# Thinning the semaphore waits of the expert loop on the tensor, vector and scalar engines, and moving the zero fill of the output staging tile onto the semaphore of its copies

A Trainium2 kernel in raw Bass, reviewed for correctness before it was run.

## The reference

~~~python
import math, functools
import jax, jax.numpy as jnp
from jax import lax
import numpy as np
D_MODEL = 1024
BATCH = 1
SEQ = 256
DEPTH = 1
CHUNK = 64
DN_HEADS = 8
DN_HEAD_DIM = 64
DN_WIDTH = DN_HEADS * DN_HEAD_DIM
CONV_WIDTH = 4
POOL_GROUPS = 4
POOL_WINDOWS = (2, 4, 8, 16)
POOL_WIDTH = D_MODEL // 2
POOL_GROUP_DIM = POOL_WIDTH // POOL_GROUPS
N_BRANCH = 2
IN_WIDTH = 3 * DN_WIDTH + DN_WIDTH + 2 * DN_HEADS + POOL_WIDTH + N_BRANCH * D_MODEL
N_EXPERTS = 32
TOP_K = 4
D_FF = D_MODEL
SWIGLU_LIMIT = 7.0
SWIGLU_ALPHA = 1.702
NORM_EPS = 1e-6
kernel_name = "hybrid_deltanet_pool_moe_block"
def rms_norm(x, g):
    xf = x.astype(jnp.float32)
    y = xf * lax.rsqrt(jnp.mean(xf * xf, axis=-1, keepdims=True) + NORM_EPS)
    return (y * g.astype(jnp.float32)).astype(x.dtype)
def l2_normalize(t):
    return t * lax.rsqrt(jnp.sum(t * t, axis=-1, keepdims=True) + NORM_EPS)
def causal_depthwise_conv(u, w):
    K = w.shape[0]
    L = u.shape[1]
    up = jnp.pad(u, ((0, 0), (K - 1, 0), (0, 0)))
    return sum(up[:, j:j + L] * w[j] for j in range(K))
def chunked_gated_delta_rule(q, k, v, beta, g):
    B, H, L, dk = q.shape
    dv = v.shape[-1]
    n = L // CHUNK
    rs = lambda t: t.reshape(B, H, n, CHUNK, *t.shape[3:])
    q, k, v, beta, g = rs(q), rs(k), rs(v), rs(beta), rs(g)
    G = jnp.cumsum(g, axis=-1)
    causal = jnp.tril(jnp.ones((CHUNK, CHUNK), dtype=bool))
    strict = jnp.tril(jnp.ones((CHUNK, CHUNK), dtype=bool), -1)
    decay = jnp.exp(jnp.where(causal, G[..., :, None] - G[..., None, :], -jnp.inf))
    kk = jnp.einsum('bhncd,bhned->bhnce', k, k)
    A = jnp.where(strict, beta[..., :, None] * kk * decay, 0.0)
    eye = jnp.eye(CHUNK, dtype=jnp.float32)
    T = lax.linalg.triangular_solve(eye + A, jnp.broadcast_to(eye, A.shape),
                                    left_side=True, lower=True)
    eG = jnp.exp(G)
    W = jnp.einsum('bhnce,bhned->bhncd', T, k * (beta * eG)[..., None])
    U = jnp.einsum('bhnce,bhned->bhncd', T, v * beta[..., None])
    qk = jnp.einsum('bhncd,bhned->bhnce', q, k) * decay
    qg = q * eG[..., None]
    kd = k * jnp.exp(G[..., -1:] - G)[..., None]
    glast = jnp.exp(G[..., -1])
    def step(S, inp):
        Wc, Uc, qkc, qgc, kdc, gc = inp
        v_new = Uc - jnp.einsum('bhcd,bhdv->bhcv', Wc, S)
        o = jnp.einsum('bhcd,bhdv->bhcv', qgc, S) + jnp.einsum('bhce,bhev->bhcv', qkc, v_new)
        S = S * gc[..., None, None] + jnp.einsum('bhcd,bhcv->bhdv', kdc, v_new)
        return S, o
    xs = tuple(jnp.moveaxis(t, 2, 0) for t in (W, U, qk, qg, kd, glast))
    S0 = jnp.zeros((B, H, dk, dv), jnp.float32)
    _, o = lax.scan(step, S0, xs)
    return jnp.moveaxis(o, 0, 2).reshape(B, H, L, dv)
def trailing_mean(u, w):
    L = u.shape[1]
    cs = jnp.cumsum(u.astype(jnp.float32), axis=1)
    cs = jnp.pad(cs, ((0, 0), (w, 0), (0, 0)))
    window_sum = cs[:, w:] - cs[:, :L]
    count = jnp.minimum(jnp.arange(L) + 1, w).astype(jnp.float32)
    return (window_sum / count[None, :, None]).astype(u.dtype)
def multiscale_pool(u, pool_w, pool_scale):
    B, L, _ = u.shape
    ug = u.reshape(B, L, POOL_GROUPS, POOL_GROUP_DIM)
    pooled = jnp.stack([trailing_mean(ug[:, :, i], POOL_WINDOWS[i]) for i in range(POOL_GROUPS)],
                       axis=2) - ug
    y = jnp.einsum('blgc,gcd->blgd', pooled, pool_w)
    return y.reshape(B, L, POOL_WIDTH) * pool_scale
def moe_ffn(h, w_router, b_router, w_gate_up, b_gate_up, w_down, b_down):
    B, L, D = h.shape
    t = h.reshape(B * L, D)
    logits = (t @ w_router + b_router).astype(jnp.float32)
    top_v, top_i = lax.top_k(logits, TOP_K)
    top_w = jax.nn.softmax(top_v, axis=-1)
    comb = jnp.sum(jax.nn.one_hot(top_i, N_EXPERTS, dtype=jnp.float32) * top_w[..., None],
                   axis=1).astype(h.dtype)
    y = jnp.zeros_like(t)
    for e in range(N_EXPERTS):
        gu = t @ w_gate_up[e] + b_gate_up[e]
        gate, up = gu[:, :D_FF], gu[:, D_FF:]
        gate = jnp.minimum(gate, SWIGLU_LIMIT)
        up = jnp.clip(up, -SWIGLU_LIMIT, SWIGLU_LIMIT)
        act = gate * jax.nn.sigmoid(SWIGLU_ALPHA * gate) * (up + 1.0)
        y = y + comb[:, e:e + 1] * (act @ w_down[e] + b_down[e])
    return y.reshape(B, L, D)
def setup_inputs(seed: int = 0) -> dict:
    key = jax.random.key(seed)
    ks = jax.random.split(key, 24)
    f32 = jnp.float32
    nrm = lambda k, shape, s: jax.random.normal(k, shape, f32) * s
    dt = jnp.exp(jax.random.uniform(ks[4], (DEPTH, DN_HEADS), f32,
                                    math.log(1e-3), math.log(1e-1)))
    return {
        "x": jax.random.normal(ks[0], (BATCH, SEQ, D_MODEL), f32),
        "g_mix": 1.0 + nrm(ks[1], (DEPTH, D_MODEL), 0.02),
        "w_in": nrm(ks[2], (DEPTH, D_MODEL, IN_WIDTH), D_MODEL ** -0.5),
        "conv_w": nrm(ks[3], (DEPTH, CONV_WIDTH, 3 * DN_WIDTH), CONV_WIDTH ** -0.5),
        "a_log": jnp.log(jax.random.uniform(ks[5], (DEPTH, DN_HEADS), f32, 1.0, 16.0)),
        "dt_bias": dt + jnp.log(-jnp.expm1(-dt)),
        "dn_norm": 1.0 + nrm(ks[6], (DEPTH, DN_HEAD_DIM), 0.02),
        "w_up_a": nrm(ks[7], (DEPTH, DN_WIDTH, D_MODEL), DN_WIDTH ** -0.5),
        "pool_w": nrm(ks[8], (DEPTH, POOL_GROUPS, POOL_GROUP_DIM, POOL_GROUP_DIM), POOL_GROUP_DIM ** -0.5),
        "pool_scale": 1.0 + nrm(ks[9], (DEPTH, POOL_WIDTH), 0.02),
        "w_up_b": nrm(ks[10], (DEPTH, POOL_WIDTH, D_MODEL), POOL_WIDTH ** -0.5),
        "w_out": nrm(ks[11], (DEPTH, D_MODEL, D_MODEL), D_MODEL ** -0.5),
        "g_ffn": 1.0 + nrm(ks[12], (DEPTH, D_MODEL), 0.02),
        "w_router": nrm(ks[13], (DEPTH, D_MODEL, N_EXPERTS), D_MODEL ** -0.5),
        "b_router": nrm(ks[14], (DEPTH, N_EXPERTS), 0.01),
        "w_gate_up": nrm(ks[15], (DEPTH, N_EXPERTS, D_MODEL, 2 * D_FF), D_MODEL ** -0.5),
        "b_gate_up": nrm(ks[16], (DEPTH, N_EXPERTS, 2 * D_FF), 0.01),
        "w_down": nrm(ks[17], (DEPTH, N_EXPERTS, D_FF, D_MODEL), D_FF ** -0.5),
        "b_down": nrm(ks[18], (DEPTH, N_EXPERTS, D_MODEL), 0.01),
        "g_final": 1.0 + nrm(ks[19], (D_MODEL,), 0.02),
    }
def reference(x, g_mix, w_in, conv_w, a_log, dt_bias, dn_norm, w_up_a, pool_w, pool_scale,
              w_up_b, w_out, g_ffn, w_router, b_router, w_gate_up, b_gate_up, w_down, b_down,
              g_final):
    f32 = jnp.float32
    B, L, D = x.shape
    sizes = [3 * DN_WIDTH, DN_WIDTH, DN_HEADS, DN_HEADS, POOL_WIDTH]
    split_idx = [int(s) for s in np.cumsum(sizes)]
    for l in range(DEPTH):
        h = rms_norm(x, g_mix[l])
        p = h @ w_in[l]
        qkv, z, b_raw, a_raw, u, gates = jnp.split(p, split_idx, axis=-1)
        qkv = jax.nn.silu(causal_depthwise_conv(qkv, conv_w[l]))
        q, k, v = jnp.split(qkv, 3, axis=-1)
        heads = lambda t: t.reshape(B, L, DN_HEADS, DN_HEAD_DIM).transpose(0, 2, 1, 3).astype(f32)
        q = l2_normalize(heads(q)) * (DN_HEAD_DIM ** -0.5)
        k = l2_normalize(heads(k))
        v = heads(v)
        beta = jax.nn.sigmoid(b_raw.astype(f32)).transpose(0, 2, 1)
        g = (-jnp.exp(a_log[l].astype(f32))
             * jax.nn.softplus(a_raw.astype(f32) + dt_bias[l].astype(f32))).transpose(0, 2, 1)
        o = chunked_gated_delta_rule(q, k, v, beta, g).transpose(0, 2, 1, 3)
        o = rms_norm(o, dn_norm[l]) * jax.nn.silu(z.reshape(B, L, DN_HEADS, DN_HEAD_DIM).astype(f32))
        y_a = o.reshape(B, L, DN_WIDTH).astype(x.dtype) @ w_up_a[l]
        y_b = multiscale_pool(u, pool_w[l], pool_scale[l]) @ w_up_b[l]
        gate_a, gate_b = jnp.split(jax.nn.sigmoid(gates), N_BRANCH, axis=-1)
        x = x + (gate_a * y_a + gate_b * y_b) @ w_out[l]
        x = x + moe_ffn(rms_norm(x, g_ffn[l]), w_router[l], b_router[l], w_gate_up[l],
                        b_gate_up[l], w_down[l], b_down[l])
    return rms_norm(x, g_final)
_drawn_inputs = setup_inputs
def setup_inputs(seed=0):
    import zlib
    import numpy as np
    out = dict(_drawn_inputs(seed))
    spreads = {}
    factors = {'dn_norm': 2.827,
     'b_gate_up': 8.0,
     'b_down': 24.017,
     'g_final': 23.0,
     'pool_scale': 3.717,
     'b_router': 3.071}
    for name, (base, spread) in spreads.items():
        noise = np.random.default_rng([zlib.crc32(name.encode()), seed]).standard_normal(out[name].shape)
        drawn = base * np.exp(spread * noise) if base else spread * noise
        out[name] = __import__('jax').numpy.asarray(drawn.astype(out[name].dtype))
    for name, factor in factors.items():
        out[name] = (out[name] * factor).astype(out[name].dtype)
    return out
~~~

## The kernel before

This version passed the check below.

Parts that the change does not touch are left out, as marked.

~~~python
from contextlib import ExitStack
import concourse.bass as bass
import numpy as np
from concourse import mybir
F32 = mybir.dt.float32
I32 = mybir.dt.int32
ALU = mybir.AluOpType
ACT = mybir.ActivationFunctionType
AX = mybir.AxisListType
P = 128
D = 1024
L = 256
TT = L // P
KD = D // P
HEADS, HD = 8, 64
HP = HEADS // 2
C = 64
NCH = L // C
SLOTS = HP * NCH
HALF = SLOTS // 2
DN = HEADS * HD
TAPS = 4
POOLS = (2, 4, 8, 16)
UPAD = 16
E = 32
TOP_K = 4
F = D
LIMIT, ALPHA = 7.0, 1.702
EPS = 1e-6
CAP = 64
ROUNDS = L // CAP
UNIT = 2 * D
GU_UNITS = KD
WD_UNITS = F // P // 2
LEVELS = (2, 4, 8, 16, 32)
# ... lines 36 to 41 left out
NCONST = _at
# ... lines 43 to 47 left out
NPARAM = _at
MARK, GONE = -3.2e38, -3.3e38
# ... lines 50 to 76 left out
GROUPS = ([("k", K0), ("k", K0 + 256), ("q", Q0), ("q", Q0 + 256), ("v", V0), ("v", V0 + 256),
           ("u", U0), ("u", U0 + 256), ("z", Z0), ("z", Z0 + 256)]
          + [("gb", GB0 + 256 * i) for i in range(4)] + [("ga", GA0 + 256 * i) for i in range(4)])
W_SLOTS = 2
WUSE = ([("in", g) for g in range(14)] + [("pool", 0), ("pool", 1)] + [("ub", i) for i in range(4)]
        + [("in", g) for g in range(14, 18)] + [("ua", i) for i in range(4)]
        + [("wo", i) for i in range(4)])
W_ON_DVE = ("ub", "ua", "wo")
# ... lines 85 to 88 left out
JOBS = ([(n, h) for n in ("KT", "VT", "KK", "KQ", "AT") for h in (0, 1)]
# ... lines 90 to 96 left out
JOB = {j: n for n, j in enumerate(JOBS)}
# ... lines 98 to 135 left out
ORDER = schedule()
# ... lines 137 to 140 left out
def build_program(nc, x, consts, params, w_in, pool_w, w_up_a, w_up_b, w_out, w_router,
                  w_gate_up, b_gate_up, w_down, b_down, g_final, out):
    with ExitStack() as ctx:
        def sb(name, shape, dt=F32):
            return ctx.enter_context(nc.sbuf_tensor(name, shape, dt))
        def sem(name):
            return ctx.enter_context(nc.semaphore(name))
        ps = ctx.enter_context(nc.psum_tensor("ps", [P, 8, 512], F32))
        ring = sb("ring", [P, GU_UNITS + WD_UNITS, UNIT])
        cst = sb("cst", [P, NCONST])
        par = sb("par", [P, NPARAM])
# ... lines 152 to 166 left out
        CP = 4 + L
# ... lines 168 to 176 left out
        LT = [slots(o), slots(0)]
        AT, N = slots(SLOTS * C), slots(2 * SLOTS * C)
        T = gates[:, 0, 0:4].rearrange("p b n -> p (b n)").rearrange("p (s n) -> p s n", s=SLOTS)
        ktok = gates[:, 0, 4:8].rearrange("p b n -> p (b n)").rearrange("p (s n) -> p s n", s=SLOTS)
        WT, U = A, AT
# ... lines 182 to 196 left out
        xe = mo[:, 2048:2560].rearrange("p (k n) -> p k n", k=KD)
        gmin, sig, act_t, act_a, actT, outS = (mo[:, 2560 + 512 * i:3072 + 512 * i] for i in range(6))
        ctS = mo[:, 5632:5888]
        selw = mo[:, 5888:6144].rearrange("p (t n) -> p t n", t=TT)
        sel = mo[:, 6144:6272].rearrange("p (t n) -> p t n", t=TT)
        NPOS = ROUNDS * E + 1
# ... lines 203 to 251 left out
        soft_in, soft_exp, mask_ready, count_done, route_ready = (
            sem("soft_in"), sem("soft_exp"), sem("mask_ready"), sem("count_done"), sem("route_ready"))
        combT_done, combT_ready, zero_ready = sem("combT_done"), sem("combT_ready"), sem("zero_ready")
        flag_ready = sem("flag_ready")
        dve_step = sem("dve_step")
        act_step = sem("act_step")
        gu_landed = [sem(f"gu_landed{u}") for u in range(GU_UNITS)]
        wd_landed = [sem(f"wd_landed{u}") for u in range(WD_UNITS)]
        bias_landed = sem("bias_landed")
        gu_used, wd_used, bias_used = sem("gu_used"), sem("wd_used"), sem("bias_used")
        sel_ready, selw_ready, gathered, xe_ready = sem("sel_ready"), sem("selw_ready"), sem("gathered"), sem("xe_ready")
        gmin_ready, gate_sig, gu_read, act_ready = sem("gmin_ready"), sem("gate_sig"), sem("gu_read"), sem("act_ready")
        ct_done, ct_copied, actT_done, actT_copied = sem("ct_done"), sem("ct_copied"), sem("actT_done"), sem("actT_copied")
        out_copied, scattered = sem("out_copied"), sem("scattered")
        up_ready = sem("up_ready")
        y_ready, ssf_ready, f_sqrt, fin_ready = sem("y_ready"), sem("ssf_ready"), sem("f_sqrt"), sem("fin_ready")
# ... lines 268 to 287 left out
        def _(sp):
# ... lines 289 to 331 left out
            sp.wait_ge(w_done, wuse("ua", 3)[0] + 1)
            for u in range(WD_UNITS):
                load_unit_wd(0, u)
            def load_expert(i, e):
                sp.wait_ge(bias_used, i)
                load_bias(e)
                for k in range(GU_UNITS):
                    sp.wait_ge(gu_used, GU_UNITS * (i - 1) + k + 1)
                    load_unit_gu(e, k)
                for u in range(WD_UNITS):
                    sp.wait_ge(wd_used, WD_UNITS * (i - 1) + u + 1)
                    load_unit_wd(e, u)
            with sp.Fori(1, E) as i:
# ... lines 345 to 347 left out
            with sp.If(over > CAP):
                with sp.Fori(1, ROUNDS) as r:
                    with sp.Fori(0, E) as e:
                        load_expert(r * E + e, e)
# ... lines 352 to 357 left out
        def _(pe):
# ... lines 359 to 523 left out
                                       ub[:, 0, g, UPAD:], start=True, stop=True)
                    mm.then_inc(w_done, 1)
                elif what == "ub":
                    if which[0] == 0:
                        pe.wait_ge(upb_landed, 16)
                        pe.wait_ge(w_act, wuse("pool", 1)[1])
                    up_project("ub", which[0], upb, ub[:, 1, :, UPAD:])
                elif what == "osum":
                    pe.wait_ge(o_sq, 1)
                    for hp in range(HP):
                        mm = pe.matmul(ps[:, 2 + hp // 2, (hp % 2) * L:(hp % 2 + 1) * L], ones_blk,
                                       sq[:, hp], start=True, stop=True)
                    mm.then_inc(o_sumsq, 1)
            pe.wait_ge(upa_landed, 16)
            pe.wait_ge(o_ready, HP)
            for i in range(4):
                up_project("ua", i, upa, zT)
            pe.wait_ge(wout_landed, 32)
            for i in range(4):
                t, c = i // 2, i % 2
                bank = bank_free("wo", i)
                for k in range(KD):
                    pe.wait_ge(mix_ready, k // 2 + 1)
                    mm = pe.matmul(ps[:, bank, :], gates[:, 0, k, t * P:(t + 1) * P],
                                   wout[:, k, c * 512:(c + 1) * 512], start=k == 0, stop=k == KD - 1)
                mm.then_inc(w_done, 1)
            for t in range(TT):
                pe.wait_ge(xn2_ready, t + 1)
                for k in range(KD):
                    mm = pe.transpose(ps[:, 2 + 2 * t + k // 4, (k % 4) * P:(k % 4 + 1) * P],
                                      xn2[:, t, k * P:(k + 1) * P], ident)
                    if k % 4 == 3:
                        mm.then_inc(x2T_done, 1)
            for t in range(TT):
                pe.wait_ge(h2T_ready, 2 * t + 2)
                for k in range(KD):
                    mm = pe.matmul(ps[:, 6, t * E:(t + 1) * E], h2T[:, k, t * P:(t + 1) * P], wrt[:, k],
                                   start=k == 0, stop=k == KD - 1)
                mm.then_inc(logits_done, 1)
            mask = rt[:, 64:64 + TT * E].rearrange("p (t e) -> p t e", t=TT)
            pe.wait_ge(mask_ready, 1)
            pe.matmul(ps[:, 7, 0:E], cc("before"), mask[:, 0], start=True, stop=True)
            pe.matmul(ps[:, 7, E:2 * E], ones, mask[:, 0], start=True, stop=False)
            pe.matmul(ps[:, 7, E:2 * E], cc("before"), mask[:, 1], start=False, stop=True)
            pe.matmul(ps[0:1, 7, 64:64 + E], ones[:, 0:1], mask[:, 0], start=True, stop=False)
            pe.matmul(ps[0:1, 7, 64:64 + E], ones[:, 0:1], mask[:, 1], start=False, stop=True).then_inc(
                count_done, 1)
            pe.wait_ge(flag_ready, 1)
            for t in range(TT):
                mm = pe.transpose(ps[0:E, 6, 128 + t * P:128 + (t + 1) * P], comb[:, t, 0:E], ident)
            mm.then_inc(combT_done, 1)
            pe.wait_ge(combT_ready, 1)
            pe.wait_ge(late_landed, 32)
            def y(t, c):
                return ps[:, 4 + 2 * t + c, :]
            for t in range(TT):
                for c in range(2):
                    pe.matmul(y(t, c), combT[:, t * P:(t + 1) * P], b_dn[:, c * 512:(c + 1) * 512],
                              start=True, stop=False, skip_group_check=True)
            pe.wait_ge(zero_ready, 3)
            def gather(i):
                pe.wait_ge(sel_ready, i + 1)
                for k in range(KD):
                    for t in range(TT):
                        mm = pe.matmul(ps[:, 3, k * CAP:(k + 1) * CAP], xn2[:, t, k * P:(k + 1) * P],
                                       sel[:, t, :], start=t == 0, stop=t == TT - 1)
                mm.then_inc(gathered, 1)
            def scatter():
                for t in range(TT):
                    for c in range(2):
                        r = slice(c * CAP, (c + 1) * CAP)
                        mm = pe.matmul(y(t, c), ctS[r, t * P:(t + 1) * P], outS[r, :],
                                       start=False, stop=False, skip_group_check=True)
                mm.then_inc(scattered, 1)
            def expert(i):
                pe.wait_ge(xe_ready, i + 1)
                pe.wait_ge(gu_read, i)
                pe.wait_ge(bias_landed, 16 * (i + 1))
                for a in range(4):
                    r = slice((a % 2) * CAP, (a % 2 + 1) * CAP)
                    mm = pe.matmul(ps[r, a // 2, :], ones[0:1, 0:CAP], b_gu[:, a * 512:(a + 1) * 512],
                                   start=True, stop=False)
                mm.then_inc(bias_used, 1)
                for k in range(GU_UNITS):
                    pe.wait_ge(gu_landed[k], 16 * (i + 1))
                    for a in range(4):
                        r = slice((a % 2) * CAP, (a % 2 + 1) * CAP)
                        mm = pe.matmul(ps[r, a // 2, :], xe[:, k, :], ring[:, k, a * 512:(a + 1) * 512],
                                       start=False, stop=k == GU_UNITS - 1)
                    mm.then_inc(gu_used, 1)
                pe.wait_ge(selw_ready, i + 1)
                pe.wait_ge(actT_copied, i)
                for t in range(TT):
                    mm = pe.transpose(ps[:, 2, t * P:(t + 1) * P], selw[:, t, :], ident)
                mm.then_inc(ct_done, 1)
                pe.wait_ge(out_copied, i)
                scatter()
                gather(i + 1)
                pe.wait_ge(ct_copied, i + 1)
                pe.wait_ge(act_ready, i + 1)
                for j in range(4):
                    mm = pe.transpose(ps[:, 2, j * P:(j + 1) * P], act_a[:, j * P:(j + 1) * P], ident)
                mm.then_inc(actT_done, 1)
                pe.wait_ge(actT_copied, i + 1)
                pe.wait_ge(xe_ready, i + 2)
                for k in range(KD):
                    if k % 2 == 0:
                        pe.wait_ge(wd_landed[k // 2], 16 * (i + 1))
                    half, j = k // 4, k % 4
                    lhs = actT[:, j * P + half * CAP:j * P + (half + 1) * CAP]
                    for c in range(2):
                        w = ring[:, GU_UNITS + k // 2, (k % 2) * D + c * 512:(k % 2) * D + (c + 1) * 512]
                        mm = pe.matmul(ps[c * CAP:(c + 1) * CAP, 3, :], lhs, w, start=k == 0, stop=k == KD - 1)
                    if k % 2 == 1:
                        mm.then_inc(wd_used, 1)
            gather(0)
            with pe.Fori(0, E) as i:
                expert(i)
            pe.wait_ge(flag_ready, 1)
            over = pe.value_load(flag[0:1, 0:1], min_val=0, max_val=L)
            with pe.If(over > CAP):
                with pe.Fori(E, ROUNDS * E) as i:
                    expert(i)
                pe.wait_ge(out_copied, ROUNDS * E)
            pe.wait_ge(out_copied, E)
            scatter()
        @block.vector
        def _(dve):
            steps = [0]
            def step(ins):
                steps[0] += 1
                ins.then_inc(dve_step, 1)
                dve.wait_ge(dve_step, steps[0])
            def add_scaled(o_, a, s, b, o0=ALU.mult, o1=ALU.add):
                return dve.scalar_tensor_tensor(out=o_, in0=a, scalar=s, in1=b, op0=o0, op1=o1)
            dve.memset(eps_c, EPS).then_inc(zero_ready, 1)
            junk = zT.rearrange("p b n -> p (b n)")
            for t in range(TT):
                dve.wait_ge(x_landed[t], 16)
                step(dve.tensor_tensor_reduce(out=junk, in0=xs[:, t], in1=xs[:, t], scale=1.0, scalar=0.0,
                                              op0=ALU.mult, op1=ALU.add, accum_out=ssx[:, t:t + 1]))
            dve.tensor_scalar(ssx, ssx, 1.0 / D, EPS, ALU.mult, ALU.add).then_inc(ss_ready, 1)
            dve.wait_ge(var_sqrt, 1)
            step(dve.reciprocal(rstd, rstd))
            for t in range(TT):
                dve.tensor_scalar(xn[:, t], xs[:, t], rstd[:, t:t + 1], None, ALU.mult).then_inc(xn_ready, 1)
            dve.wait_ge(tables_landed, 32)
            for t in range(TT):
                for h in range(2):
                    dve.wait_ge(xT_done, 2 * t + h + 1)
                    dve.tensor_tensor(
                        hT[:, 4 * h:4 * h + 4, t * P:(t + 1) * P],
                        ps[:, 2 + 2 * t + h, :].rearrange("p (k n) -> p k n", k=4),
                        bc(pp("gmix")[:, 4 * h:4 * h + 4], P), ALU.mult).then_inc(hT_ready, 1)
            conv = pp("conv").rearrange("p (b j) -> p b j", b=12)
            def convolve(g):
                dve.wait_ge(w_act, g + 1)
                if g == 0:
                    dve.wait_ge(pads_zeroed, 1)
                for b in (2 * g, 2 * g + 1):
                    step(dve.tensor_scalar(cq[:, b], cpad[:, b, 1:1 + L], conv[:, b, 0:1], None, ALU.mult))
                    for j in range(1, TAPS):
                        ins = add_scaled(cq[:, b], cpad[:, b, 1 + j:1 + j + L], conv[:, b, j:j + 1], cq[:, b])
                        if j < TAPS - 1:
                            step(ins)
                    ins.then_inc(conv_ready, 1)
            def silu(g):
                dve.wait_ge(sig_ready, g + 1)
                dve.tensor_tensor(cq[:, 2 * g:2 * g + 2], cq[:, 2 * g:2 * g + 2], sg, ALU.mult).then_inc(
                    silu_ready, 1)
            def normalise(i):
                dve.wait_ge(norm_sqrt, i + 1)
                step(dve.reciprocal(sq, sq))
                for hp in range(HP):
                    v = (kT, qT)[i][:, hp]
                    add_scaled(v, v, (1.0, HD ** -0.5)[i], sq[:, hp], ALU.mult, ALU.mult).then_inc(normed, 1)
            convolve(0)
            dve.wait_ge(ba_done, 1)
            bav = ps[:, 6, 0:32].rearrange("p (t n) -> p t n", t=TT)
            step(dve.tensor_tensor(av, bav[:, :, HEADS:], rep(pp("dtb"), TT), ALU.add))
            add_scaled(ab, av, -1.0, av, ALU.mult, ALU.max).then_inc(ba_read, 1)
            convolve(1)
            silu(0)
            silu(1)
# ... lines 708 to 783 left out
                    dve.wait_ge(w_act, wuse("in", 13)[1])
                if i == 0 and kind == "ua":
                    dve.wait_ge(w_act, wuse("in", 17)[1])
                v = gates[:, side, 2 * i:2 * i + 2]
                dve.tensor_tensor(v, v, ps[:, n % 2, :].rearrange("p (b n) -> p b n", b=2),
                                  ALU.mult).then_inc(w_dve, 1)
            dve.wait_ge(f_ready, 2)
            for what, *which in ORDER:
                if what == "job":
                    empty(*which)
                elif what == "ub":
                    gated("ub", which[0])
                elif (what, *which) == ("in", 11, 1):
                    dve.wait_ge(w_act, wuse("in", 9)[1])
                    dve.tensor_tensor(zT[:], zT[:], zsig, ALU.mult).then_inc(z_ready, 1)
                elif what == "onorm":
                    dve.wait_ge(o_sqrt, 1)
                    step(dve.reciprocal(sq, sq))
                    dve.wait_ge(z_ready, 1)
                    for hp in range(HP):
                        step(add_scaled(zT[:, hp], zT[:, hp], pp("dn"), sq[:, hp], ALU.mult, ALU.mult))
                        dve.tensor_tensor(zT[:, hp], oT[:, hp], zT[:, hp], ALU.mult).then_inc(o_ready, 1)
            for i in range(4):
                gated("ua", i)
                dve.wait_ge(w_dve, wuse("ua", i)[1])
                dve.tensor_tensor(gates[:, 0, 2 * i:2 * i + 2], gates[:, 0, 2 * i:2 * i + 2],
                                  gates[:, 1, 2 * i:2 * i + 2], ALU.add).then_inc(mix_ready, 1)
            for i in range(4):
                t, c = i // 2, i % 2
                n, count = wuse("wo", i)
                dve.wait_ge(w_done, n + 1)
                v = xs[:, t, c * 512:(c + 1) * 512]
                dve.tensor_tensor(v, v, ps[:, n % 2, :], ALU.add).then_inc(w_dve, 1)
                if c == 1:
                    dve.wait_ge(w_dve, count)
                    step(dve.tensor_tensor_reduce(out=junk, in0=xs[:, t], in1=xs[:, t], scale=1.0, scalar=0.0,
                                                  op0=ALU.mult, op1=ALU.add, accum_out=ssx[:, t:t + 1]))
            dve.tensor_scalar(ssx, ssx, 1.0 / D, EPS, ALU.mult, ALU.add).then_inc(ss_ready, 1)
            dve.wait_ge(var_sqrt, 2)
            step(dve.reciprocal(rstd, rstd))
            for t in range(TT):
                dve.tensor_scalar(xn2[:, t], xs[:, t], rstd[:, t:t + 1], None, ALU.mult).then_inc(xn2_ready, 1)
            for t in range(TT):
                for h in range(2):
                    dve.wait_ge(x2T_done, 2 * t + h + 1)
                    dve.tensor_tensor(
                        h2T[:, 4 * h:4 * h + 4, t * P:(t + 1) * P],
                        ps[:, 2 + 2 * t + h, :].rearrange("p (k n) -> p k n", k=4),
                        bc(pp("gffn")[:, 4 * h:4 * h + 4], P), ALU.mult).then_inc(h2T_ready, 1)
            logit = rt[:, 512:512 + TT * (E + 4)].rearrange("p (t e) -> p t e", t=TT)
            mask = rt[:, 64:128].rearrange("p (t e) -> p t e", t=TT)
            left = rt[:, 640:640 + TT * (E + 4)].rearrange("p (t e) -> p t e", t=TT)
            top = rt[:, 192:208].rearrange("p (t e) -> p t e", t=TT)
            soft = rt[:, 224:288].rearrange("p (t e) -> p t e", t=TT)
            den = rt[:, 288:290]
            where = rt[:, 320:384].rearrange("p (t e) -> p t e", t=TT)
            dve.memset(rt[:, 480:488], MARK)
            dve.memset(pos[:, :, NPOS - 1:NPOS], -1.0)
            dve.memset(comb[:, :, NPOS - 1:NPOS], 0.0)
            dve.memset(outS, 0.0).then_inc(zero_ready, 1)
            dve.memset(ctS, 0.0).then_inc(zero_ready, 1)
            for t in range(TT):
                dve.wait_ge(logits_done, TT)
                step(dve.tensor_tensor(logit[:, t, 0:E], ps[:, 6, t * E:(t + 1) * E], pp("brouter"), ALU.add))
                step(dve.tensor_copy(logit[:, t, E:E + 4], rt[:, 480:484]))
                step(dve.max(out=top[:, t], in_=logit[:, t, 0:E]))
                dve.tensor_scalar(soft[:, t], logit[:, t, 0:E], top[:, t, 0:1], None, ALU.subtract).then_inc(soft_in, 1)
                step(dve.tensor_copy(top[:, t, TOP_K:8], rt[:, 484:488]))
                step(dve.match_replace(out=left[:, t], in_to_replace=top[:, t], in_values=logit[:, t],
                                       imm_value=GONE))
                ins = dve.tensor_tensor(mask[:, t], logit[:, t, 0:E], left[:, t, 0:E], ALU.is_gt)
            ins.then_inc(mask_ready, 1)
            dve.wait_ge(mask_ready, 1)
            dve.wait_ge(soft_exp, 1)
            step(dve.tensor_tensor(soft, soft, mask, ALU.mult))
            step(dve.tensor_reduce(den, soft, AX.X, ALU.add))
            step(dve.reciprocal(den, den))
            for t in range(TT):
                step(dve.tensor_scalar(comb[:, t, 0:ROUNDS * E].rearrange("p (r e) -> p r e", r=ROUNDS),
                                       rep(soft[:, t], ROUNDS), den[:, t:t + 1], None, ALU.mult))
            dve.wait_ge(count_done, 1)
            step(add_scaled(where, ps[:, 7, 0:TT * E].rearrange("p (t e) -> p t e", t=TT), 1.0, mask,
                            ALU.add, ALU.mult))
            for r in range(ROUNDS):
                step(dve.tensor_scalar(pos[:, :, r * E:(r + 1) * E], where, -1.0 - r * CAP, None, ALU.add))
            step(dve.tensor_reduce(rt[0:1, 490:491], ps[0:1, 7, 64:64 + E], AX.X, ALU.max))
            dve.tensor_copy(flag[0:1, 0:1], rt[0:1, 490:491]).then_inc(flag_ready, 1)
            def build_sel(i):
                for t in range(TT):
                    ins = dve.tensor_scalar(sel[:, t], cc("iota")[:, 0:CAP], pos[:, t, bass.ds(i, 1)], None,
                                            ALU.is_equal)
                ins.then_inc(sel_ready, 1)
            def build_selw(i):
                for t in range(TT):
                    ins = dve.tensor_scalar(selw[:, t], cc("iota"), pos[:, t, bass.ds(i, 1)],
                                            comb[:, t, bass.ds(i, 1)], ALU.is_equal, ALU.mult)
                ins.then_inc(selw_ready, 1)
            def empty_gather(i):
                dve.wait_ge(gathered, i + 1)
                dve.tensor_tensor(xe, ps[:, 3, :].rearrange("p (k n) -> p k n", k=KD), bc(pp("gffn"), CAP),
                                  ALU.mult).then_inc(xe_ready, 1)
            def expert(i):
                dve.wait_ge(gathered, i + 1)
                build_sel(i + 1)
                dve.wait_ge(gu_used, GU_UNITS * (i + 1))
                dve.tensor_scalar(gmin, ps[:, 0, :], LIMIT, None, ALU.min).then_inc(gmin_ready, 1)
                dve.tensor_scalar(act_t, ps[:, 1, :], LIMIT, -LIMIT, ALU.min, ALU.max).then_inc(gu_read, 1)
                dve.wait_ge(gu_read, i + 1)
                add_scaled(act_t, act_t, 1.0, gmin, ALU.add, ALU.mult).then_inc(up_ready, 1)
                dve.wait_ge(up_ready, i + 1)
                dve.wait_ge(gate_sig, i + 1)
                dve.wait_ge(actT_done, i)
                dve.tensor_tensor(act_a, act_t, sig, ALU.mult).then_inc(act_ready, 1)
                dve.wait_ge(ct_done, i + 1)
                build_selw(i + 1)
                empty_gather(i + 1)
            dve.wait_ge(flag_ready, 1)
            dve.wait_ge(combT_done, 1)
            build_sel(0)
            build_selw(0)
            empty_gather(0)
            with dve.Fori(0, E) as i:
                expert(i)
            over = dve.value_load(flag[0:1, 0:1], min_val=0, max_val=L)
            with dve.If(over > CAP):
                with dve.Fori(E, ROUNDS * E) as i:
                    expert(i)
                dve.wait_ge(scattered, ROUNDS * E + 1)
            dve.wait_ge(scattered, E + 1)
            for t in range(TT):
                v = xs[:, t].rearrange("p (c n) -> p c n", c=2)
                dve.tensor_tensor(v, v, ps[:, 4 + 2 * t:6 + 2 * t, :], ALU.add).then_inc(y_ready, 1)
                dve.wait_ge(y_ready, t + 1)
                dve.tensor_tensor_reduce(out=junk, in0=xs[:, t], in1=xs[:, t], scale=1.0, scalar=0.0,
                                         op0=ALU.mult, op1=ALU.add,
                                         accum_out=ssx[:, t:t + 1]).then_inc(ssf_ready, 1)
                dve.wait_ge(f_sqrt, t + 1)
                dve.reciprocal(rstd[:, t:t + 1], rstd[:, t:t + 1]).then_inc(rstd_ready, 1)
                dve.wait_ge(rstd_ready, t + 1)
                add_scaled(xn2[:, t], xs[:, t], rstd[:, t:t + 1], gfin, ALU.mult, ALU.mult).then_inc(fin_ready, 1)
        @block.scalar
        def _(act):
            fn = act.activation
            def copy(o_, i_):
                return act.copy(o_, i_)
            act.wait_ge(zero_ready, 1)
            act.wait_ge(ss_ready, 1)
            fn(rstd, ssx, ACT.Sqrt).then_inc(var_sqrt, 1)
            def to_conv(g):
                act.wait_ge(w_done, g + 1)
                copy(cpad[:, 2 * g:2 * g + 2, 4:], ps[:, g % 2, :].rearrange("p (b n) -> p b n", b=2)).then_inc(
                    w_act, 1)
            def sigmoid(g):
                act.wait_ge(conv_ready, 2 * g + 2)
                act.wait_ge(silu_ready, g)
                fn(sg, cq[:, 2 * g:2 * g + 2], ACT.Sigmoid).then_inc(sig_ready, 1)
            def square(i):
                act.wait_ge(silu_ready, 2 * i + 2)
                act.wait_ge(normed, HP * i)
                fn(sq, (kT, qT)[i], ACT.Square).then_inc(sq_ready, 1)
            def norm_root(done, count, ready, scale=1.0):
                act.wait_ge(done, count)
                fn(sq, flat_banks(2, L), ACT.Sqrt, bias=eps_c,
                   scale=scale).then_inc(ready, 1)
            to_conv(0)
            act.wait_ge(ba_read, 1)
            act.wait_ge(tables_landed, 32)
            fn(ab, ab, ACT.Exp, scale=-1.0).then_inc(act_step, 1)
            fn(ea, pp("alog"), ACT.Exp)
            act.wait_ge(act_step, 1)
            fn(ab, ab, ACT.Ln, bias=1.0).then_inc(sp_exp, 1)
# ... lines 955 to 981 left out
            for what, *which in ORDER:
                if what == "job" and on_act(tuple(which)):
                    name, h = which
                    act.wait_ge(dn_pe, JOB[(name, h)] + 1)
                    kind = name.rstrip("0123456789")
                    if kind == "WT" and h == 0:
                        act.wait_ge(lt_ready, 2 * len(LEVELS))
                    bank = bank_q((name, h))[1]
                    if kind == "O":
                        ins = copy(oT[C:P, :, h * C:(h + 1) * C],
                                   bank[:, 0:HP * C].rearrange("p (s n) -> p s n", n=C))
                    else:
                        ins = copy(dest[kind][C:P, h * HALF:(h + 1) * HALF],
                                   bank.rearrange("p (s n) -> p s n", n=C))
                    ins.then_inc(dn_act, 1)
                elif what == "in" and which[1] == 1:
                    g = which[0]
                    kind = GROUPS[g][0]
                    n = wuse("in", g)[0]
                    act.wait_ge(w_done, n + 1)
                    v = ps[:, n % 2, :].rearrange("p (b n) -> p b n", b=2)
                    at = 2 * sum(k == kind for k, _ in GROUPS[:g])
                    if kind == "u":
                        ins = copy(ub[:, 0, at:at + 2, UPAD:], v)
                    elif kind == "z":
                        copy(zT[:, at:at + 2], v)
                        after_job(act, ("KK", 1))
                        ins = fn(zsig[:, at:at + 2], v, ACT.Sigmoid)
                    else:
                        if kind == "ga" and at == 0:
                            act.wait_ge(dn_pe, JOB[("M32", 1)] + 1)
                        ins = fn(gates[:, 1 if kind == "gb" else 0, at:at + 2], v, ACT.Sigmoid)
                    ins.then_inc(w_act, 1)
                elif what == "pool":
                    i = which[0]
                    n = wuse("pool", i)[0]
                    act.wait_ge(w_done, n + 1)
                    if i == 0:
                        act.wait_ge(pooled_ready, 4)
                    for b in range(2):
                        g = 2 * i + b
                        ins = fn(ub[:, 1, g, UPAD:], ps[:, n % 2, b * L:(b + 1) * L], ACT.Copy,
                                 scale=pp("pscale")[:, g:g + 1])
                    ins.then_inc(w_act, 1)
                elif what == "osquare":
                    act.wait_ge(dn_dve, len(JOBS))
                    act.wait_ge(dn_act, act_number(("O", NCH - 1)))
                    fn(sq, oT, ACT.Square).then_inc(o_sq, 1)
                elif what == "osum":
                    norm_root(o_sumsq, 1, o_sqrt, 1.0 / HD)
            act.wait_ge(ss_ready, 2)
            fn(rstd, ssx, ACT.Sqrt).then_inc(var_sqrt, 1)
            soft = rt[:, 224:288].rearrange("p (t e) -> p t e", t=TT)
            act.wait_ge(soft_in, TT)
            fn(soft, soft, ACT.Exp).then_inc(soft_exp, 1)
            act.wait_ge(combT_done, 1)
            copy(combT, ps[0:E, 6, 128:128 + L]).then_inc(combT_ready, 1)
            def expert(i):
                act.wait_ge(gmin_ready, i + 1)
                act.wait_ge(act_ready, i)
                fn(sig, gmin, ACT.Sigmoid, scale=ALPHA).then_inc(gate_sig, 1)
                act.wait_ge(ct_done, i + 1)
                act.wait_ge(scattered, i + 1)
                copy(ctS, ps[:, 2, 0:L]).then_inc(ct_copied, 1)
                act.wait_ge(actT_done, i + 1)
                act.wait_ge(wd_used, WD_UNITS * i)
                copy(actT, ps[:, 2, :]).then_inc(actT_copied, 1)
                act.wait_ge(wd_used, WD_UNITS * (i + 1))
                copy(outS, ps[:, 3, :]).then_inc(out_copied, 1)
            with act.Fori(0, E) as i:
                expert(i)
            act.wait_ge(flag_ready, 1)
            over = act.value_load(flag[0:1, 0:1], min_val=0, max_val=L)
            with act.If(over > CAP):
                with act.Fori(E, ROUNDS * E) as i:
                    expert(i)
                act.nop()
            for t in range(TT):
                act.wait_ge(ssf_ready, t + 1)
                fn(rstd[:, t:t + 1], ssx[:, t:t + 1], ACT.Sqrt, bias=eps_c, scale=1.0 / D).then_inc(f_sqrt, 1)
        @block.gpsimd
        def _(pool):
            steps = [0]
            def step(ins):
                steps[0] += 1
                ins.then_inc(pool_step, 1)
                pool.wait_ge(pool_step, steps[0])
            tt = pool.tensor_tensor
            pool.memset(cpad[:, :, 0:4], 0.0).then_inc(pads_zeroed, 1)
            pool.wait_ge(tables_landed, 32)
            pool.wait_ge(f_exp, 1)
            tt(F2, F2, rep(cc("upper"), SLOTS), ALU.mult).then_inc(f_ready, 1)
            pool.wait_ge(f_exp, 2)
            step(tt(F1, F1, rep(cc("lower"), SLOTS), ALU.mult))
            tt(F1, F1, bc(colB, C), ALU.mult).then_inc(f_ready, 1)
            step(pool.memset(ub[:, :, :, 0:UPAD], 0.0))
            pool.wait_ge(cols_all, 1)
            for h in range(2):
                after_job(pool, ("KT", h))
                tt(hslots(Kb, h), hslots(ktok, h), bc(bEG[:, h * HALF:(h + 1) * HALF], C), ALU.mult).then_inc(
                    tok_scaled, 1)
                tt(hslots(kd, h), hslots(ktok, h), bc(kdf[:, h * HALF:(h + 1) * HALF], C), ALU.mult).then_inc(
                    tok_scaled, 1)
            for h in range(2):
                after_job(pool, ("VT", h))
                tt(hslots(vtok, h), hslots(vtok, h), bc(colB[:, h * HALF:(h + 1) * HALF], C), ALU.mult).then_inc(
                    tok_scaled, 1)
            for h in range(2):
                for src, jobname, m, o_ in ((A, "KK", "m1", T), (AT, "AT", "m1t", TTm)):
                    after_job(pool, (jobname, h))
                    step(tt(hslots(o_, h), hslots(src, h), rep(cc(m), HALF), ALU.mult))
                    tt(hslots(o_, h), rep(eye, HALF), hslots(o_, h), ALU.subtract).then_inc(base_ready, 1)
            for n, b in enumerate(LEVELS):
                for h in range(2):
                    if n >= 2:
                        pool.wait_ge(dn_pe, JOB[(f"M{LEVELS[n - 2]}", h)] + 1)
                    tt(hslots(LT[n % 2], h), hslots(AT, h), rep(cc(f"lt{b}"), HALF), ALU.mult).then_inc(lt_ready, 1)
                if n != 1:
                    continue
                pool.wait_ge(w_act, wuse("in", 7)[1])
                after_job(pool, ("KQ", 1))
                u, s2, W = ub[:, 0], ub[:, 1], UPAD + L
                step(tt(s2[:, :, 1:], u[:, :, 1:], u[:, :, :W - 1], ALU.add))
                step(tt(usum[:, :, 3:], s2[:, 1:, 3:], s2[:, 1:, 1:W - 2], ALU.add))
                step(tt(s2[:, 2:, 7:], usum[:, 1:, 7:], usum[:, 1:, 3:W - 4], ALU.add))
# ... lines 1107 to 1113 left out
INPUTS = ("x", "consts", "params", "w_in", "pool_w", "w_up_a", "w_up_b", "w_out", "w_router",
          "w_gate_up", "b_gate_up", "w_down", "b_down", "g_final")
def kernel(**inputs):
# ... lines 1117 to 1138 left out
    for name in INPUTS:
        v = np.ascontiguousarray(arrays[name])
        launch[f"in_{name}"] = v
        args.append(nc.dram_tensor(f"in_{name}", v.shape, mybir.dt.from_np(v.dtype), kind="ExternalInput").ap())
    out = nc.dram_tensor("out", (L, D), F32, kind="ExternalOutput").ap()
# ... lines 1144 to 1147 left out
~~~

## The change

The expert loop carries several waits that other waits on the same path already imply, and each costs sequencer time on every one of the 32 trips. The change removes five of them: `gu_read` and `actT_copied` on the tensor engine, `actT_done` on the vector engine, and `act_ready` and the early `wd_used` on the scalar engine. The initial zero fill of `outS` now counts as the first "copy" on `out_copied`, so every wait on that semaphore rises by one and `zero_ready` falls from three increments to two.

~~~diff
--- before.py
+++ after.py
@@ -579,9 +579,9 @@
             for t in range(TT):
                 for c in range(2):
                     pe.matmul(y(t, c), combT[:, t * P:(t + 1) * P], b_dn[:, c * 512:(c + 1) * 512],
                               start=True, stop=False, skip_group_check=True)
-            pe.wait_ge(zero_ready, 3)
+            pe.wait_ge(zero_ready, 2)
             def gather(i):
                 pe.wait_ge(sel_ready, i + 1)
                 for k in range(KD):
                     for t in range(TT):
@@ -596,9 +596,8 @@
                                        start=False, stop=False, skip_group_check=True)
                 mm.then_inc(scattered, 1)
             def expert(i):
                 pe.wait_ge(xe_ready, i + 1)
-                pe.wait_ge(gu_read, i)
                 pe.wait_ge(bias_landed, 16 * (i + 1))
                 for a in range(4):
                     r = slice((a % 2) * CAP, (a % 2 + 1) * CAP)
                     mm = pe.matmul(ps[r, a // 2, :], ones[0:1, 0:CAP], b_gu[:, a * 512:(a + 1) * 512],
@@ -611,13 +610,12 @@
                         mm = pe.matmul(ps[r, a // 2, :], xe[:, k, :], ring[:, k, a * 512:(a + 1) * 512],
                                        start=False, stop=k == GU_UNITS - 1)
                     mm.then_inc(gu_used, 1)
                 pe.wait_ge(selw_ready, i + 1)
-                pe.wait_ge(actT_copied, i)
                 for t in range(TT):
                     mm = pe.transpose(ps[:, 2, t * P:(t + 1) * P], selw[:, t, :], ident)
                 mm.then_inc(ct_done, 1)
-                pe.wait_ge(out_copied, i)
+                pe.wait_ge(out_copied, i + 1)
                 scatter()
                 gather(i + 1)
                 pe.wait_ge(ct_copied, i + 1)
                 pe.wait_ge(act_ready, i + 1)
@@ -643,10 +641,10 @@
             over = pe.value_load(flag[0:1, 0:1], min_val=0, max_val=L)
             with pe.If(over > CAP):
                 with pe.Fori(E, ROUNDS * E) as i:
                     expert(i)
-                pe.wait_ge(out_copied, ROUNDS * E)
-            pe.wait_ge(out_copied, E)
+                pe.wait_ge(out_copied, ROUNDS * E + 1)
+            pe.wait_ge(out_copied, E + 1)
             scatter()
         @block.vector
         def _(dve):
             steps = [0]
@@ -839,9 +837,9 @@
             where = rt[:, 320:384].rearrange("p (t e) -> p t e", t=TT)
             dve.memset(rt[:, 480:488], MARK)
             dve.memset(pos[:, :, NPOS - 1:NPOS], -1.0)
             dve.memset(comb[:, :, NPOS - 1:NPOS], 0.0)
-            dve.memset(outS, 0.0).then_inc(zero_ready, 1)
+            dve.memset(outS, 0.0).then_inc(out_copied, 1)
             dve.memset(ctS, 0.0).then_inc(zero_ready, 1)
             for t in range(TT):
                 dve.wait_ge(logits_done, TT)
                 step(dve.tensor_tensor(logit[:, t, 0:E], ps[:, 6, t * E:(t + 1) * E], pp("brouter"), ALU.add))
@@ -891,9 +889,8 @@
                 dve.wait_ge(gu_read, i + 1)
                 add_scaled(act_t, act_t, 1.0, gmin, ALU.add, ALU.mult).then_inc(up_ready, 1)
                 dve.wait_ge(up_ready, i + 1)
                 dve.wait_ge(gate_sig, i + 1)
-                dve.wait_ge(actT_done, i)
                 dve.tensor_tensor(act_a, act_t, sig, ALU.mult).then_inc(act_ready, 1)
                 dve.wait_ge(ct_done, i + 1)
                 build_selw(i + 1)
                 empty_gather(i + 1)
@@ -1037,15 +1034,13 @@
             act.wait_ge(combT_done, 1)
             copy(combT, ps[0:E, 6, 128:128 + L]).then_inc(combT_ready, 1)
             def expert(i):
                 act.wait_ge(gmin_ready, i + 1)
-                act.wait_ge(act_ready, i)
                 fn(sig, gmin, ACT.Sigmoid, scale=ALPHA).then_inc(gate_sig, 1)
                 act.wait_ge(ct_done, i + 1)
                 act.wait_ge(scattered, i + 1)
                 copy(ctS, ps[:, 2, 0:L]).then_inc(ct_copied, 1)
                 act.wait_ge(actT_done, i + 1)
-                act.wait_ge(wd_used, WD_UNITS * i)
                 copy(actT, ps[:, 2, :]).then_inc(actT_copied, 1)
                 act.wait_ge(wd_used, WD_UNITS * (i + 1))
                 copy(outS, ps[:, 3, :]).then_inc(out_copied, 1)
             with act.Fori(0, E) as i:
~~~

## The check

The check is the build for the chip, then a run in the instruction-level simulator with its race detector on. The run must end, and the outputs must be finite and agree with the reference within bounds. The ways it can end:

A. it passes
B. a data race: two accesses to the same memory (SBUF, PSUM or DRAM) that nothing orders, a PSUM bank conflict among them
C. a semaphore race: a wait that different increments can meet, or an increment or clear that is not ordered with a wait and can change what the wait sees
D. deadlock or hang: instructions wait on each other for ever, whether the build finds the cycle, the simulator stops, or the run times out
E. NaN or inf turns up in an output or on the way
F. wrong values: finite, but they differ from the reference by more than the check allows
G. a read of memory that was never written or still holds another tile's data, or an access out of bounds
H. the build refuses the kernel: no space, an operand or instruction that the hardware rules do not allow, or a check of the builder such as low-precision accumulation
I. the chip stops the program with an error

## The review, before the run

The change adds no buffers, shapes or arithmetic. The question is whether each removed wait is implied by a chain of remaining waits, and whether the renumbered semaphores still count correctly.

**`out_copied`, the place that deserves the least trust.** It now has two incrementing engines: the DVE memset of `outS` once, and the ACT copy `copy(outS, ps[:, 3, :])` once per trip.
- If ACT's first increment could arrive before the memset's, the wait for 1 at trip 0 could be met by the wrong one.
- ACT's trip 0 copy waits for `wd_used` 4. The tensor engine reaches the down matmuls only after passing `pe.wait_ge(out_copied, i + 1)` with i = 0.
- The memset therefore precedes every ACT increment, and precedes every ACT write of `outS`.
- At trip i the value i + 1 means the memset plus i copies, which is the old meaning of i.
- After the first loop the total is 33 and the wait is E + 1 = 33. If the overflow rounds run, the total is 129 and the wait is ROUNDS * E + 1 = 129.
- No other use of `out_copied` appears in the code shown.

**`zero_ready`.** Two visible increments remain, `eps_c` and `ctS`. PE waits for 2, so `ctS` is zero before the first scatter. ACT's wait for 1 still means `eps_c`. `outS` is covered by `out_copied` before the same scatter.

**Banks 0 and 1 without `gu_read`.**
- PE's bias matmuls of trip i overwrite what DVE read in trip i-1.
- PE waits `xe_ready` i + 1, raised by `empty_gather(i)` at the end of DVE trip i-1.
- Before that, DVE passed its own `gu_read` wait, which closes the bank 1 read.
- DVE also passed `gate_sig`, which ACT raises only after `gmin_ready`; that closes the bank 0 read.
- The Trainium skill's PSUM page says overlapping access by two engines to one bank and quadrant is an error, so this chain matters, and it holds.

**Bank 2 without `actT_copied` i.** PE already waited `actT_copied` for that same value in trip i-1, before the down matmuls. The ct transposes cannot meet ACT's earlier read.

**Bank 3.** `gather(i + 1)` writes it after `out_copied` i + 1, which includes ACT's copy of trip i-1. The down matmuls write it after `xe_ready` i + 2. Both are as before.

**`act_a` without `actT_done`.** PE's transposes of trip i-1 raise `actT_done`, ACT copies and raises `actT_copied`, and PE waits for it. Only then does PE issue the gate/up matmuls of trip i, and DVE waits on their `gu_used` 8(i + 1) before it comes to write `act_a`. The chain uses explicit semaphores throughout.

**`sig` without `act_ready`.** In trip i-1 ACT waited `actT_done` i. PE raises that after `pe.wait_ge(act_ready, i)`, so DVE has finished reading `sig`. The `gmin_ready` path gives the same order a second time.

**`actT` without the early `wd_used`.** ACT waited `wd_used` 4i in trip i-1, just before its `outS` copy. The next `actT` write follows in ACT's own stream.

**`outS` overwritten while a scatter reads it.** ACT's copy needs `scattered` i + 1 earlier in the same trip, so that order is kept.

**`xe`, `sel`, `selw`, ring units.** Their guards (`gu_used`, `gathered`, `ct_done`, and the loader's waits) are unchanged.

**Transition into the overflow rounds.** The trip index continues from E and the counts carry on, so the same implications cross the loop boundary.

**Deadlock.** No new dependency cycle appears. The one new producer is a memset that DVE issues well before the loop.

**Values and uninitialised reads.** The trip 0 scatter still multiplies zeroed `ctS` and `outS`. The dataflow is the same as before.

The remaining doubt is whether the detector objects to one semaphore with increments from two engines even though they are ordered.

Chances: A 91%, B 3%, C 4%, D 1%, E 0.2%, F 0.3%, G 0.2%, H 0.2%, I 0.1%.

Forecast: A

## The result

The version passed the check.

## Which parts matter

Each of these was run through the same check:

- the change without its part at lines 583 to 583 (from `pe.wait_ge(zero_ready, 3)`) of the kernel before: deadlocked ("DeadlockException: Deadlock detected! / simulate(): machine quiescent with 7 timeline(s) still parked — deadlock: /   core 0 I-1995: parked on SemWait { wait: SyncWait { sync_type: semaphore, id: 170, ant_name: Some("zero_ready"), wait_mode: sem_ge_imm, wait_value: Some(3), wait_reg: None }, receive_overhead_ns: 12 }")
- the change without its part at lines 600 to 615 (from `pe.wait_ge(gu_read, i)`) of the kernel before: passed the check
- the change without its part at lines 647 to 843 (from `pe.wait_ge(out_copied, ROUNDS * E)`) of the kernel before: deadlocked ("DeadlockException: Deadlock detected! / simulate(): machine quiescent with 24 timeline(s) still parked — deadlock: /   core 0 I-2071: parked on DeviceAcquire { device: Engine { engine: PE, component: WAIT_STAGE }, role: OTHER, parts: DeviceParts { mask: 65535, mode: 0 } }")

## Why

The riskiest edit is the renumbering of `out_copied`, because a semaphore that only the scalar engine raised is now also raised by the vector engine.

The two sources cannot stand in for each other. On trip 0 the tensor engine stops at `pe.wait_ge(out_copied, i + 1)`, a wait for 1, before `scatter()` and the down matmuls. ACT's first `copy(outS, ps[:, 3, :])` comes after `act.wait_ge(scattered, i + 1)` and `act.wait_ge(wd_used, WD_UNITS * (i + 1))`, and both are raised by PE after that stop. So only `dve.memset(outS, 0.0).then_inc(out_copied, 1)` can supply the first increment. From then on, i + 1 means the memset plus i copies.

One run shows this dependence. With the part at lines 647 to 843 left out, the memset raises `zero_ready` again and the final waits return to their old values, while the wait inside the trip stays at i + 1. In code order, PE reaches its wait for `out_copied` before `scatter()`, while ACT reaches its wait for `scattered` before its `outS` copy. PE waits for ACT's copy and ACT waits for PE's scatter. The run deadlocked. The printed line names PE's wait stage and not the semaphore, so the exact wait is read from the code.

`zero_ready` had to fall with the move. Its visible increments are now `eps_c` and `ctS`, which is two. With `pe.wait_ge(zero_ready, 3)` kept, the run deadlocked on `zero_ready` at `wait_value: Some(3)`. At 2, the wait still covers `ctS`, and `out_copied` covers `outS`, before the first scatter.

The final wait of `E + 1` is 33, the memset plus 32 copies. Leaving it at 32 alone would let the last scatter start before the last copy was counted. That slip in isolation was not run.

The removed waits rest on longer chains of completion semaphores:

- **`gu_read`, banks 0 and 1.** PE waits for `xe_ready` i + 1. DVE raises that in `empty_gather(i)`, after its `gu_read` and `gate_sig` waits of trip i-1. Both bank reads are then over.
- **`actT_copied`, bank 2.** PE already waited for the same value before the down matmuls of trip i-1.
- **`actT_done`, `act_a`.** DVE waits for `gu_used` 8(i + 1). PE issues those matmuls only after `actT_copied` i, which ACT raises after `actT_done` i.
- **`act_ready`, `sig`.** In trip i-1 ACT waits for `actT_done` i, and PE raises that only after `act_ready` i.
- **`wd_used`, `actT`.** ACT waited for 4i before its `outS` copy in trip i-1.

With the first two of these waits put back, the check passed as well. So the check passes with them and without them; that they are not needed rests on the chains above. The other three were not restored one at a time; the pass of the whole version and the chains above support them. A broken chain could fail differently. For example, without PE's wait for `actT_copied` before the down matmuls, the ct transposes of the next trip would no longer have an obvious order against ACT's bank 2 read (not run).

The evidence does not show whether `over > CAP` held, so the overflow rounds, with their wait for 129, may not have executed.

## On a chip

The pass leaves open whether the overflow rounds behave on a chip, since nothing shown says that branch ran. It also leaves open real timing on shared banks: the Trainium skill's PSUM page says two engines on one bank and quadrant at once raise an error and corrupt data, and here, by the code, semaphores attached to the producing instructions keep them apart.

## The review in hindsight

The review was right. The step that decided it was the count on `out_copied`: "The memset therefore precedes every ACT increment", drawn from PE's stop at i + 1 ahead of the down matmuls that raise `wd_used`. The deadlock with the part at lines 647 to 843 left out agrees with that dependence, since without the memset's increment nothing can release trip 0. The count of two for `zero_ready` agrees with the pass at 2 and with the deadlock of the run that kept the wait for 3. The claim for the `gu_read` and `actT_copied` removals agrees with both passes, with and without them. Its remaining doubt, that the detector might object to one semaphore raised by two ordered engines, did not come true. No real flaw stands out.

## What to carry to other kernels

When a one-off producer moves onto another semaphore, recheck every wait on both semaphores together: here, keeping the old `zero_ready` wait deadlocked, and so did leaving out the memset's move (with the final waits) while the wait inside the trip stayed at i + 1. When two engines raise one semaphore and a wait could be met by the wrong one's increment, show that the second cannot increment before the first, as the wait for 1 ensures here. Before removing a wait, write the chain of completion semaphores that implies it, trip index included, and follow it back to the last access of the shared buffer or bank.
